# A change to a kernel

A Trainium2 kernel in raw Bass. Each change is traced through the code before it is run; then its result is given, and at the end why.

## The inputs

From the reference program:

~~~python
D_MODEL = 1024
BATCH = 1
SEQ = 512
DEPTH = 1
DEC_BATCH = 8
DEC_SEQ = 8
PAST_LEN = 512
PAGE_SIZE = 128
D_MIX = D_MODEL
C_POOL = D_MIX // 2
POOL_WINDOWS = (2, 4, 8, 16)
POOL_GC = C_POOL // len(POOL_WINDOWS)
POOL_HIST = max(POOL_WINDOWS) - 1
D_ATT = D_MIX - C_POOL
HEAD_DIM = 64
N_HEADS = D_ATT // HEAD_DIM
IDX_HEADS = 8
IDX_DIM = 64
TOPK_MAX = 256
N_BUCKETS = 32
MAX_DISTANCE = 128
D_FF = 4 * D_MODEL
Q_BLOCK = 128
EPS = 1e-6
OFF_Q = C_POOL
OFF_K = OFF_Q + D_ATT
OFF_V = OFF_K + D_ATT
OFF_QI = OFF_V + D_ATT
OFF_KI = OFF_QI + IDX_HEADS * IDX_DIM
OFF_WI = OFF_KI + IDX_DIM
D_IN = OFF_WI + IDX_HEADS
kernel_name = "hybrid_pool_dsa_decoder_step"
_drawn_inputs = setup_inputs
def setup_inputs(seed: int = 0) -> dict:
    key = jax.random.key(seed)
    ks = jax.random.split(key, 24)
    f32 = jnp.float32
    n_pages = PAST_LEN // PAGE_SIZE
    n_phys = (DEC_BATCH * n_pages * 5) // 4
    nrm = lambda k, shape, s: jax.random.normal(k, shape, f32) * s
    page_table = jax.random.permutation(ks[0], n_phys)[:DEC_BATCH * n_pages]
    page_table = page_table.reshape(DEC_BATCH, n_pages).astype(jnp.int32)
    return {
        "x_prompt": nrm(ks[1], (BATCH, SEQ, D_MODEL), 1.0),
        "x_sample": nrm(ks[2], (DEC_BATCH, DEC_SEQ, D_MODEL), 1.0),
        "cache_k": nrm(ks[3], (DEPTH, n_phys, PAGE_SIZE, N_HEADS, HEAD_DIM), 1.0),
        "cache_v": nrm(ks[4], (DEPTH, n_phys, PAGE_SIZE, N_HEADS, HEAD_DIM), 1.0),
        "cache_kidx": nrm(ks[5], (DEPTH, n_phys, PAGE_SIZE, IDX_DIM), 1.0),
        "state_pool": nrm(ks[6], (DEPTH, DEC_BATCH, POOL_HIST, C_POOL), 1.0),
        "page_table": page_table,
        "c_prompt": nrm(ks[7], (BATCH, D_MODEL), 1.0),
        "c_sample": nrm(ks[8], (DEC_BATCH, D_MODEL), 1.0),
        "rel_bias": nrm(ks[9], (N_BUCKETS, N_HEADS), 0.5),
        "ada_w": nrm(ks[10], (DEPTH, D_MODEL, 6 * D_MODEL), 0.3 * D_MODEL ** -0.5),
        "ada_b": nrm(ks[11], (DEPTH, 6 * D_MODEL), 0.02),
        "ln1_pre": 1.0 + nrm(ks[12], (DEPTH, D_MODEL), 0.05),
        "ln1_post": 1.0 + nrm(ks[13], (DEPTH, D_MODEL), 0.05),
        "ln2_pre": 1.0 + nrm(ks[14], (DEPTH, D_MODEL), 0.05),
        "ln2_post": 1.0 + nrm(ks[15], (DEPTH, D_MODEL), 0.05),
        "w_in": nrm(ks[16], (DEPTH, D_MODEL, D_IN), D_MODEL ** -0.5),
        "pool_w": nrm(ks[17], (DEPTH, len(POOL_WINDOWS), POOL_GC, POOL_GC), POOL_GC ** -0.5),
        "pool_scale": 1.0 + nrm(ks[18], (DEPTH, C_POOL), 0.1),
        "w_out": nrm(ks[19], (DEPTH, D_MIX, D_MODEL), D_MIX ** -0.5),
        "w_ff1": nrm(ks[20], (DEPTH, D_MODEL, D_FF), D_MODEL ** -0.5),
        "w_ff2": nrm(ks[21], (DEPTH, D_FF, D_MODEL), D_FF ** -0.5),
    }
def setup_inputs(seed=0):
    import zlib
    import numpy as np
    out = dict(_drawn_inputs(seed))
    spreads = {}
    factors = {'ln1_post': 3.843, 'ln2_pre': 3.854, 'ln2_post': 4.048}
    for name, (base, spread) in spreads.items():
        noise = np.random.default_rng([zlib.crc32(name.encode()), seed]).standard_normal(out[name].shape)
        drawn = base * np.exp(spread * noise) if base else spread * noise
        out[name] = __import__('jax').numpy.asarray(drawn.astype(out[name].dtype))
    for name, factor in factors.items():
        out[name] = (out[name] * factor).astype(out[name].dtype)
    return out
~~~

## The kernel

This version passes the check below. Parts that the changes do not touch are left out, as marked.

~~~python
from contextlib import ExitStack
import numpy as np
import concourse.bass as bass
from concourse import mybir
F32 = mybir.dt.float32
F32R = mybir.dt.float32r
I32 = mybir.dt.int32
ALU = mybir.AluOpType
ACT = mybir.ActivationFunctionType
AX_X = mybir.AxisListType.X
D = 1024
KC = D // 128
TP = 512
NT = TP // 128
DB, DS = 8, 8
TS = DB * DS
PAST, PAGE = 512, 128
NPG = PAST // PAGE
H, HD = 8, 64
# ... lines 20 to 49 left out
def constants():
# ... lines 51 to 60 left out
    for bp in range(4):
        for b2 in range(2):
            own[r // DS % 2 == b2, bp, 2 * bp + b2] = 1.0
# ... lines 64 to 81 left out
    for g, w in enumerate(WINDOWS):
# ... lines 83 to 94 left out
FILL = [*range(12, 20), *range(8, 12), *range(20, 24)]
def plan_pieces():
# ... lines 97 to 100 left out
    p += [("ada", i) for i in FILL]
# ... lines 102 to 106 left out
AT = {key: n for n, key in enumerate(PIECES)}
SPLIT = [n for n, key in enumerate(PIECES) if key[0] != "ada"]
NTH = {n: x for x, n in enumerate(SPLIT)}
POOL_LOW = (AT[("u", 0)], AT[("u", 1)])
BY_UNITS = SPLIT[NTH[AT[("w1", 4)]]:]
HI_NTH = {n: x for x, n in enumerate(n for n in SPLIT if n not in BY_UNITS)}
DVE_LOW = {n: x for x, n in enumerate(n for n in HI_NTH if n not in POOL_LOW)}
ADA_NTH = {key[1]: x for x, key in enumerate(key for key in PIECES if key[0] == "ada")}
# ... lines 115 to 122 left out
def plan_norms():
# ... lines 124 to 134 left out
    return {key: n for n, key in enumerate(squares)}, {key: n for n, key in enumerate(roots)}
# ... lines 136 to 138 left out
def plan_banks():
    use, count = {}, [0] * 8
    def take(key, bank):
        count[bank] += 1
        use[key] = (bank, count[bank])
    take("cT", 3)
    take("rowsT", 7)
    take(("ada", 1), 0), take(("ada", 5), 1), take(("ada", 3), 2), take(("ada", 7), 2)
    take(("modT", 0, 0), 3), take(("modT", 0, 1), 3)
    for kc in range(KC):
        take(("hT", 0, kc), 4 + (kc if kc < 4 else kc % 2))
    take(("hTS", 0), 3)
    for i in range(2):
        take(("qi", 2 * i), 6 * i), take(("qi", 2 * i + 1), 6 * i + 1), take(("qiR", i), 2), take(("qiS", i), 2)
    take("ki", 0), take("kw", 1), take("kiR", 2), take("kiS", 3), take("kiwi", 4)
    take("wiT", 4), take("wiR", 5)
    take("biasrow", 6)
    for t in range(1, NT):
        for h in range(H):
            take(("ix", t, h), (3 if h // 2 % 2 == 0 else 6) + h % 2)
    for bp in range(4):
        take(("kxT", bp), 5)
        take(("ixS", bp), 6), take(("ixSn", bp), 7)
        if bp == 0:
            take("scS", 3), take("scSn", 4)
    take("hist", 5)
    for kind, i in (("k", 0), ("k", 1), ("q", 0), ("u", 0), ("u", 1), ("q", 1)):
        take((kind, 2 * i), 0), take((kind, 2 * i + 1), 1), take((kind + "R", i), 2), take((kind + "S", i), 2)
    for g in range(NG):
        take(("uo", g), 3 + g % 2)
    for t in range(NT + 1):
        take(("kout", t), 5 + t % 3)
    for t in range(NT + 1):
        take(("v", t), 3 + t)
    for g in range(NG):
        take(("pm", g), g % 2), take(("pmS", g), 2)
    for n in range(NT * H + 4):
        if n < NT * H:
            take(("lg", n), 3 + n % 2)
        if n >= 5 and n % 2 == 1:
            take(("pv", (n - 5) // 2), 6 + n // 2 % 2)
        if 2 <= n <= NT * H + 1:
            take(("pT", n - 2), 5 if n % 2 else 2)
        if n >= 2 and n % 4 == 0 and n <= NT * H:
            take(("ada", FILL[n // 2 - 1]), n // 4 % 2)
        if n in MOD_AT:
            take(("modT", 1, MOD_AT.index(n)), (MOD_AT.index(n) + 1) % 2)
    for b in range(DB):
        for c in range(4):
            take(("KT", b, c), (4 * b + c) % 3)
    for bp in range(4):
        take(("lgS", bp), 3), take(("lgSn", bp), 4)
        take(("pTS", bp), 5), take(("pTSn", bp), 6)
        take(("pvR", bp), 7), take(("pvS", bp), 6)
    take(("gP", 0, 0), 0), take(("gP", 0, 1), 1), take(("gS", 0), 2)
    for nh in range(2):
        for t in range(NT + 1):
            take(("wo", nh, t), LATE_BANK[t] if nh else 3 + t)
    take(("hTS", 1), 3)
    for kc in range(KC):
        take(("hT", 1, kc), 4 - kc % 2)
    take(("gP", 1, 0), 5), take(("gP", 1, 1), 6), take(("gS", 1), 7)
    for f in range(QF):
        for i in range(4):
            p = 4 * f + i
            if f == 0:
                for u in range(4):
                    take(("w1", 2 * i + u // 2, u % 2), (4 * i + u) % 3)
                continue
            a, b, c, d = (0, 1, 3, 2) if p % 2 == 0 else (4, 5, 7, 6)
            take(("P1", p), a), take(("P6", p), b), take(("C11", p), a), take(("P67", p), b)
            take(("P5", p), c), take(("P4", p), d), take(("P53", p), c)
        for nh in range(2):
            for t in range(NT + 1):
                take(("w2", f, nh, t), LATE_BANK[t] if nh and f == QF - 1 else 3 + t)
    return use
USE = plan_banks()
PRODUCTS = ("P1", "P6", "C11", "P67", "P5", "P4", "P53")
MIXED = {"P5": 1, "P6": 2, "P67": 3, "P4": 4}
def plan_rooms():
    held, order = [None] * 8, []
    at = NTH[AT[("w1", 4)]] % NSPLIT * 4
    for k in range(4):
        held[at + k], held[(at + k + 4) % 8] = ("w2", 2), ("w2", 3)
    for n in SPLIT[NTH[AT[("w1", 4)]]:]:
# ... lines 224 to 226 left out
    for x, key in enumerate(order):
# ... lines 228 to 231 left out
UNIT_NO = {key: n + 1 for n, key in enumerate(UNITS)}
# ... lines 233 to 241 left out
def build_program(nc, a, o, spans):
    ctx = ExitStack()
    with ctx:
# ... lines 245 to 247 left out
        def sb(name, shape, dt=F32, stack=ctx):
            return stack.enter_context(nc.sbuf_tensor(name, shape, dt))
# ... lines 250 to 304 left out
        qiv_lo = sb("qiv_lo", [128, 4, TP], F32R, mix)
# ... lines 306 to 344 left out
        k_t = sb("k_t", [128, 2, 4, PAST], stack=dec)
# ... lines 346 to 349 left out
        q_pad = sb("q_pad", [128, 4, DB, 32], stack=dec)
# ... lines 351 to 388 left out
        S = Signals()
# ... lines 390 to 395 left out
        def full(eng, key):
            b, n = USE[key]
            eng.wait_ge(bank_full[b], n)
            return psum[b]
        def free(ins, key):
            ins.then_inc(bank_free[USE[key][0]], 1)
# ... lines 402 to 451 left out
        for n, (kind, i) in enumerate(PIECES):
# ... lines 453 to 465 left out
        N_AT = NT * H
# ... lines 467 to 504 left out
        def _(sp):
            def load_piece(n):
                kind, i = PIECES[n]
                before = [m for m in range(n) if raw_slot(m) == raw_slot(n)]
                if before and PIECES[before[-1]][0] == "ada":
                    ada_read(sp, PIECES[before[-1]][1])
                elif before:
                    low_done(sp, before[-1])
# ... lines 513 to 516 left out
                if kind == "ada":
                    x = 512 * (i // 2)
                    sp.dma_start(v, ada[:, half, x:x + 512]).then_inc(s, 16)
                elif kind == "v":
                    sp.dma_start(v, w_in[:, half, OFF_V:OFF_QI]).then_inc(s, 16)
                elif kind in COL0:
                    x = COL0[kind] + 256 * i
                    sp.dma_start(v, w_in[:, :, x:x + 256]).then_inc(s, 16)
                elif kind == "kiwi":
                    sp.dma_start(v[:, :, 0:64], w_in[:, :, OFF_KI:OFF_WI]).then_inc(s, 16)
                    sp.dma_start(v[:, :, 64:128], w_in[:, :, OFF_KI:OFF_WI]).then_inc(s, 16)
                    sp.dma_start(v[:, :, 128:136], w_in[:, :, OFF_WI:D_IN]).then_inc(s, 16)
                elif kind == "poolw":
                    sp.dma_start(v, a["pool_w"][0].rearrange("g p n -> p g n")).then_inc(s, 16)
                elif kind == "wo":
                    nh = i // 2
                    sp.dma_start(v, w_o[:, half, 512 * nh:512 * nh + 512]).then_inc(s, 16)
                elif kind == "w1":
                    sp.dma_start(v, w_1[:, :, 256 * i:256 * i + 256]).then_inc(s, 16)
                else:
                    f, nh, k = i // 4, i % 4 // 2, 4 * (i % 2)
                    sp.dma_start(v, w_2[:, 8 * f + k:8 * f + k + 4, 512 * nh:512 * nh + 512]).then_inc(s, 16)
            sp.dma_start(c_in[0:1, :], a["c_prompt"]).then_inc(S["c_in_landed"], 16)
            sp.dma_start(c_in[1:9, :], a["c_sample"]).then_inc(S["c_in_landed"], 16)
            sp.dma_start(cst[:], a["consts"]).then_inc(S["consts_in"], 16)
            sp.dma_start(x_in[:, 0:NT, :], xp).then_inc(S["x_landed"], 16)
            sp.dma_start(x_in[0:TS, NT, :], xs).then_inc(S["x_landed"], 16)
            for n in range(AT[("k", 0)]):
                load_piece(n)
            page = []
            sp.wait_ge(S["table_in"], 16)
            for n in range(AT[("k", 0)], AT[("ada", 12)] + 2):
                load_piece(n)
                for i in range(len(page), min(len(page) + 4, DB * NPG)):
                    page.append(sp.value_load(table[0:1, i:i + 1], min_val=0, max_val=ck.shape[0] - 1))
            def load_page(b, g, cache, rooms, landed):
                x = b % len(rooms)
                sp.dma_start(rooms[x][:, g, :], cache[bass.ds(page[b * NPG + g], 1)].rearrange("o p n -> (o p) n"))\
                    .then_inc(landed[x], 16)
            def load_pages(b, cache, rooms, landed):
                for g in range(NPG):
                    load_page(b, g, cache, rooms, landed)
            sp.wait_ge(S["pool_lo"], NG)
            for n in range(AT[("ada", 12)] + 2, AT[("wo", 0)]):
                load_piece(n)
                x = n - AT[("ada", 12)] - 2
                if x < 2 * NPG:
                    load_page(x // NPG, x % NPG, ck, k_rooms, k_page_in)
            full(sp, ("lg", N_AT - 2))
            full(sp, ("lg", N_AT - 1))
            load_pages(2, ck, k_rooms, k_page_in)
            for b in range(2):
                load_pages(b, cv, v_rooms, v_page_in)
            full(sp, ("KT", 0, 3))
            load_pages(3, ck, k_rooms, k_page_in)
            for b in (4, 5):
                full(sp, ("KT", b - 3, 3))
                load_pages(b, ck, k_rooms, k_page_in)
            load_pages(2, cv, v_rooms, v_page_in)
            full(sp, ("KT", 3, 3))
            load_pages(6, ck, k_rooms, k_page_in)
            full(sp, ("pv", N_AT // 2 - 1))
            load_pages(3, cv, v_rooms, v_page_in)
            full(sp, ("pvR", 0))
            full(sp, ("KT", 4, 3))
            load_pages(7, ck, k_rooms, k_page_in)
            for b in (4, 5):
                load_pages(b, cv, v_rooms, v_page_in)
            load_piece(AT[("wo", 0)])
            full(sp, ("pvR", 1))
            for b in (6, 7):
                load_pages(b, cv, v_rooms, v_page_in)
            load_piece(AT[("wo", 1)])
            for n in range(AT[("wo", 0)] + 2, len(PIECES)):
                load_piece(n)
            yp = o["y_p"][0].rearrange("(t p) d -> p t d", p=128)
            ys = o["y_s"].rearrange("b t d -> (b t) d")
            for j, t in enumerate(LATE):
                for nh in range(2):
                    s = slice(512 * nh, 512 * nh + 512)
                    sp.wait_ge(S["y_ok"], 2 * j + nh + 1)
                    if t < NT:
                        sp.dma_start(yp[:, t, s], x_res[:, t, s]).then_inc(S["y_out"], 16)
                    else:
                        sp.dma_start(ys[:, s], x_res[0:TS, t, s]).then_inc(S["y_out"], 16)
            sp.wait_ge(S["y_out"], 16 * 2 * (NT + 1))
        @block.gpsimd
        def _(pool):
            link = Chain(pool, pool_chain)
# ... lines 606 to 629 left out
            pool.dma_start(toep[:, :, :], bass.AP(tensor=dram_shifts.tensor, offset=127, ap=[[383, 128], [128 * 384, H], [1, 256]]))\
                .then_inc(S["toep_in"], 16)
            for h in range(H):
                pool.dma_start(toep_s[16 * h:16 * h + 16, :],
                               bass.AP(tensor=dram_shifts.tensor, offset=128 * 384 * h + 127, ap=[[0, 2], [383, DS], [1, 136]]))\
                    .then_inc(S["toep_in"], 16)
# ... lines 636 to 671 left out
            for t in range(NT):
# ... lines 673 to 676 left out
                if t == 0:
                    pool.wait_ge(S["toep_in"], 16 * (1 + H))
# ... lines 679 to 695 left out
            evacuated(pool, ("lg", N_AT - 2))
            evacuated(pool, ("lg", N_AT - 1))
# ... lines 698 to 700 left out
            link(nc.gpsimd.memset(q_pad[:], 0.0))
            for hh in range(2):
                for b2 in range(2):
                    for c in range(4):
                        r, x = slice(64 * hh, 64 * hh + 64), 16 * hh + DS * b2
                        nc.gpsimd.tensor_copy(q_pad[r, c, b2::2, x:x + DS],
                                              q_s[r, c, :].rearrange("p (b y t) -> p y b t", b=4, y=2)[:, b2])\
# ... lines 708 to 725 left out
        def _(pe):
# ... lines 727 to 740 left out
            def mm(out, lhsT, rhs, start, stop):
                return nc.tensor.matmul(out, lhsT, rhs, start=start, stop=stop, skip_group_check=True)
# ... lines 743 to 752 left out
            def modulation(i):
                n = AT[("ada", i)]
                pe.wait_ge(raw_landed[raw_slot(n)], landed_at[n])
                r = raw_piece(n).rearrange("p (c n) -> p c n", c=4)
                if i % 2 == 0:
                    mod_bank[0] = claim(("ada", i + 1))
                out = mod_bank[0]
                for k4 in range(4):
                    last = mm(out[32 * k4:32 * k4 + 32, :], c_pad[:, 4 * (i % 2) + k4, :], r[:, k4, :],
                              i % 2 == 0, i % 2 == 1)
                if i % 2:
                    done(last, ("ada", i))
                else:
                    last.then_inc(S["ada_half"], 1)
# ... lines 767 to 785 left out
            modulation(0)
            keep_busy(5, 1)
            modulation(1)
# ... lines 789 to 791 left out
            modulation(4)
            keep_busy(5, 1)
            modulation(5)
# ... lines 795 to 801 left out
            modulation(2)
# ... lines 803 to 858 left out
            def index_queries():
                hi0, lo0, both0 = piece("qi", 0)
                outs0 = [claim(("qi", j)) for j in range(2)]
                for kc in range(4):
                    list(rows_chunk(outs0, hi0, lo0, kc))
                    if kc == 0:
                        modulation(3)
# ... lines 866 to 869 left out
                modulation(6)
                hi1, lo1, both1 = piece("qi", 1)
                outs1 = [claim(("qi", 2 + j)) for j in range(2)]
                for kc in range(4):
                    list(rows_chunk(outs1, hi1, lo1, kc))
                    if kc == 0:
                        modulation(7)
                    elif kc == 1:
                        done(turned_quarter(out, 3), ("modT", 0, 1))
                for kc in range(4, KC):
                    for j, last in enumerate(rows_chunk(outs0, hi0, lo0, kc)):
# ... lines 881 to 886 left out
                for kc in range(4, KC):
                    for j, last in enumerate(rows_chunk(outs1, hi1, lo1, kc)):
# ... lines 889 to 928 left out
            for b2 in range(2):
                last = mm(out[64 * b2:64 * b2 + 64, 0:TS], cc("heads", H), wi_t[:, :], True, True)
# ... lines 931 to 963 left out
            for bp in range(4):
# ... lines 965 to 967 left out
                for b2 in range(2):
                    r = slice(64 * b2, 64 * b2 + 64)
# ... lines 970 to 972 left out
                for b2 in range(2):
                    r, b = slice(64 * b2, 64 * b2 + 64), 2 * bp + b2
# ... lines 975 to 984 left out
                last1 = mm(sc[0:TS, :], wi_b[:, bp, :], rows[:, bp % 2, 0:PAST], bp == 0, bp == 3)
                last2 = mm(scn[0:TS, 0:DS], wi_b[:, bp, :], rows[:, bp % 2, PAST:LS], bp == 0, bp == 3)
                if bp == 3:
                    done(last1, "scS")
# ... lines 989 to 1080 left out
                done(turn(out[0:TS, 128:256], new_u[:, TS * g:TS * g + TS], 128), ("uo", g))
            def first_channels():
                evacuated(pe, ("u", 1))
                evacuated(pe, ("uS", 0))
                for g in range(2):
                    turn_channels(g)
            first_channels()
            project("q", 1)
            evacuated(pe, ("u", 3))
            evacuated(pe, ("uS", 1))
            for g in range(2, NG):
                turn_channels(g)
            turn_keys()
            def pool_maps(g):
                if g == NG:
                    return
                hi, lo, _ = piece("poolw", 0)
                pe.wait_ge(S["pool_lo"], g + 1)
                wh, wl = hi[:, g, :], lo[:, g, :]
                for key, cols in ((("pm", g), slice(0, TP)), (("pmS", g), slice(TP, TP + TS))):
                    out = claim(key)[:, 0:cols.stop - cols.start]
                    mm(out, wh, pt_hi[:, cols], True, False)
                    mm(out, wh, pt_lo[:, cols], False, False)
                    done(mm(out, wl, pt_hi[:, cols], False, True), key)
            by_token("v", 0, ("v",), act_hi, act_lo, act_s, between=pool_maps)
            evacuated(pe, ("q", 3))
            def turn_pages(b, blocks=range(4)):
                pe.wait_ge(k_page_in[b % 3], 16 * NPG * (b // 3 + 1))
                for c in blocks:
                    out = claim(("KT", b, c))
                    for g in range(NPG):
                        last = turn(out[:, 128 * g:128 * g + 128], k_rooms[b % 3][:, g, 128 * c:128 * c + 128], 128)
                    done(last, ("KT", b, c))
            for n in range(N_AT + 4):
                if n == N_AT + 3:
                    turn_pages(0, range(3))
                if n == 2:
                    evacuated(pe, ("pmS", NG - 1))
                    keep_busy(2, 2)
                if n < N_AT and n % 2 == 0:
                    t, c = n // H, n % H // 2
                    L = 128 * (t + 1)
                    two_heads([("lg", n), ("lg", n + 1)], q_hi, q_lo, lambda r, c: k_hi[r, c, 0:L],
                              lambda r, c: k_lo[r, c, 0:L], c, slice(128 * t, 128 * t + 128), L)
                if n >= 5 and n % 2 == 1:
                    p = (n - 5) // 2
                    t, c = 2 * p // H, 2 * p % H // 2
                    if p == 0:
                        evacuated(pe, ("v", NT - 1))
                    evacuated(pe, ("pT", 2 * p))
                    evacuated(pe, ("pT", 2 * p + 1))
                    out = claim(("pv", p))[:, 0:256].rearrange("p (x n) -> p x n", x=2)
                    v = slice(128 * c, 128 * c + 128)
                    for kb in range(t + 1):
                        ph, pl = pair_probs(turned_hi, p, kb), pair_probs(turned_lo, p, kb)
                        mm(out, qiv_hi[:, kb, v], ph, kb == 0, False)
                        mm(out, qiv_hi[:, kb, v], pl, False, False)
                        last = mm(out, qiv_lo[:, kb, v], ph, False, kb == t)
                    done(last, ("pv", p))
                if 2 <= n <= N_AT + 1:
                    m = n - 2
                    pe.wait_ge(S["probs_ok"], m + 1)
                    out = claim(("pT", m))
                    for kb in range(m // H + 1):
                        last = turn(out[:, 128 * kb:128 * kb + 128], probs[:, m % 3, 128 * kb:128 * kb + 128], 128)
                    done(last, ("pT", m))
                if 2 <= n <= N_AT and n % 2 == 0:
                    modulation(FILL[n // 2 - 1])
                if n in MOD_AT:
                    key = ("modT", 1, MOD_AT.index(n))
                    done(turned_quarter(claim(key), key[2], 12), key)
            turn_pages(0, range(3, 4))
            turn_pages(1)
            pe.wait_ge(S["padded"], 16)
            pe.wait_ge(S["chosen"], NT)
            evacuated(pe, ("kS", 1))
            def sample_logits(bp):
                out, new = claim(("lgS", bp)), claim(("lgSn", bp))
                ex = expand[:, 128 * bp:128 * bp + 128]
                mm(out[:, :], ex, score_s[:, 0:PAST], True, False)
                mm(new[:, 0:DS], ex, score_s[:, PAST:LS], True, False)
                for b2 in range(2):
                    for c in range(4):
                        b = 2 * bp + b2
                        evacuated(pe, ("KT", b, c))
                        last1 = mm(out[32 * c:32 * c + 32, :], q_pad[:, c, b, :], k_t[:, b2, c, :], False, b2 == 1)
                for b2 in range(2):
                    for c in range(4):
                        b = 2 * bp + b2
                        last2 = mm(new[32 * c:32 * c + 32, 0:DS], q_pad[:, c, b, :], k_s[:, c, b * DS:(b + 1) * DS], False, b2 == 1)
                done(last1, ("lgS", bp))
                done(last2, ("lgSn", bp))
            def turn_sample_probs(bp):
                pe.wait_ge(S["prob_new"], bp + 1)
                out = claim(("pTS", bp))
                for g in range(NPG):
                    last = turn(out[:, 128 * g:128 * g + 128], rows[:, bp % 2, 128 * g:128 * g + 128], 128)
                done(last, ("pTS", bp))
                done(turn(claim(("pTSn", bp))[0:64, 0:128], p_new[:, :], 128), ("pTSn", bp))
            def sample_values(bp):
                evacuated(pe, ("pTSn", bp))
                evacuated(pe, ("pTS", bp))
                out = claim(("pvR", bp))
                for b2 in range(2):
                    y = slice(128 * b2, 128 * b2 + 128)
                    room = (2 * bp + b2) % 4
                    pe.wait_ge(v_page_in[room], 16 * NPG * (bp // 2 + 1))
                    for g in range(NPG):
                        for c in range(4):
                            r, v = slice(32 * c, 32 * c + 32), slice(128 * c, 128 * c + 128)
                            mm(out[r, y], p_t[:, g, r], v_rooms[room][:, g, v], g == 0, False)
                    for c in range(4):
                        r, v = slice(32 * c, 32 * c + 32), slice(128 * c, 128 * c + 128)
                        last = mm(out[r, y], p_t[64:128, 4, r], v_s[:, v], False, True)
                done(last, ("pvR", bp))
            def turn_sample_output(bp):
                evacuated(pe, ("pvR", bp))
                out = claim(("pvS", bp))
                for b2 in range(2):
                    last = turn(out[:, 128 * b2:128 * b2 + 128], pv_rows[:, 128 * b2:128 * b2 + 128], 128)
                done(last, ("pvS", bp))
# ... lines 1202 to 1211 left out
            turn_pages(2)
            turn_pages(3)
            for bp in range(4):
# ... lines 1215 to 1220 left out
                if bp < 2:
                    turn_pages(2 * bp + 4)
                    turn_pages(2 * bp + 5)
# ... lines 1224 to 1232 left out
            evacuated(pe, ("pv", N_AT // 2 - 1))
# ... lines 1234 to 1320 left out
        def _(act):
# ... lines 1322 to 1328 left out
            def run(out, in_, func=ACT.Copy, **kw):
                return nc.scalar.activation(out, in_, func, **kw)
# ... lines 1331 to 1393 left out
            def modulation(i):
                out = full(act, ("ada", i))
                if i in (13, 9):
                    full(act, ("modT", 0, 1) if i == 13 else ("modT", 1, 3))
                x = 256 * (ADA_ROW[i] - 1)
                free(run(mod_rows[:, x:x + 512], out[:, :]), ("ada", i))
# ... lines 1400 to 1404 left out
            modulation(1)
            free(run(rows_t[:, :], full(act, "rowsT")[:, 0:52]), "rowsT")
            modulation(5)
            hi_until(AT[("qi", 0)] + 1)
            turned_hidden(0, range(4))
            modulation(3)
            hi_until(AT[("qi", 1)] + 1)
            modulation(7)
# ... lines 1413 to 1421 left out
            def qi_tail(i, out):
                for hh in range(2):
                    for b2 in range(2):
                        dst = qi_s[64 * b2:64 * b2 + 64].rearrange("p b (c x t) -> p x c b t", x=2, t=DS)
                        src = out[64 * hh:64 * hh + 64, 0:2 * TS].rearrange("p (c b y t) -> p y c b t", c=2, b=4, y=2)
                        ins = run(dst[:, hh, 2 * i:2 * i + 2], src[:, b2])
# ... lines 1428 to 1520 left out
            for g in range(2, NG):
                last_rows(g)
            for t in range(NT + 1):
                r = rows_of(t)
                n, ins = stage_copy(full(act, ("kout", t))[0:r, :], r)
                free(ins, ("kout", t))
                evacuated(act, ("kout", t))
                store(n, r, heads(o["k_p"][0, 0, 128 * t:128 * t + 128]) if t < NT
                      else o["k_s"][0].rearrange("b t h d -> (b t) (h d)"))
            q_tail(1, full(act, ("qS", 1)))
            hi_until(AT[("v", 1)] + 1)
            for g in range(NG):
                act.wait_ge(S["pooled"], g + 1)
                src = u_t[:, g, :]
                if g >= 1:
                    full(act, ("pmS", g - 1))
                run(pt_hi[:, 0:TP], src[:, 16:16 + TP])
                run(pt_hi[:, TP:TP + TS].rearrange("p (b t) -> p b t", b=DB),
                    src[:, 16 + TP:].rearrange("p (b s) -> p b s", b=DB)[:, :, SEG - DS:]).then_inc(S["pool_hi"], 1)
                if g == 0:
                    hi_until(AT[("poolw", 0)] + 1)
                    act.wait_ge(S["half_done"], 1)
                if g == 1:
                    run(tmp_s[:, :], full(act, ("v", NT))[TS:2 * TS, :]).then_inc(S["v_low_rows"], 1)
                out = full(act, ("v", g))
                run(qiv_hi[:, g, :], out[:, :])
                n, ins = stage_copy(out[:, :], 128)
                ins.then_inc(S["v_staged"], 1)
                act.wait_ge(S["v_staged"], g + 1)
                store(n, 128, heads(o["v_p"][0, 0, 128 * g:128 * g + 128]))
                for key, dst in ((("pm", g), act_hi[:, g, :]), (("pmS", g), act_s[:, g, 0:TS])):
                    out = full(act, key)
                    n = dst.shape[1]
# ... lines 1554 to 1560 stand in the diff
                        t, h = m // H, m % H
                        r = slice(64 * (h % 2), 64 * (h % 2) + 64)
                        run(act_hi[r, 4 + h // 2, 128 * t:128 * t + 128], head_output(out, m)).then_inc(S["o_hi"], 1)
                if n < N_AT:
                    L = 128 * (n // H + 1)
                    evacuated(act, ("lg", n))
                    run(probs[:, n % 3, 0:L], probs[:, n % 3, 0:L], ACT.Exp, bias=soft[:, n % 3, 1:2], scale=-1.0,
                        accum_out=soft[:, n % 3, 2:3]).then_inc(S["exps"], 1)
# ... lines 1569 to 1594 stand in the diff
                    accum_out=soft[:, bp % 2, 2:3]).then_inc(S["exp_s"], 1)
            keep_keys(2, 0)
            sample_exp(0)
            keep_keys(2, 2)
            keep_keys(3, 0), keep_keys(3, 2)
            for bp in range(4):
                out = full(act, ("pTS", bp))
                if bp >= 1:
                    full(act, ("pvR", bp - 1))
                free(run(p_t[:, 0:4, :], out[:, :].rearrange("p (g n) -> p g n", g=NPG)), ("pTS", bp))
                free(run(p_t[64:128, 4, :], full(act, ("pTSn", bp))[0:64, 0:128]), ("pTSn", bp))
                if bp < 3:
                    sample_exp(bp + 1)
                if bp >= 1:
                    full(act, ("pvS", bp - 1))
                free(run(pv_rows[:, :], full(act, ("pvR", bp))[:, 0:256]), ("pvR", bp))
                if bp < 2:
                    for b in (2 * bp + 4, 2 * bp + 5):
                        keep_keys(b, 0), keep_keys(b, 2)
                out = full(act, ("pvS", bp))
                for hh in range(2):
                    run(sample_rows(hh, 16 * bp), turned_out(out, hh)).then_inc(S["os_hi"], 1)
                if bp == 2:
                    hi_until(AT[("wo", 0)] + 1)
            def keep_tokens(kind, f, nh, copy, low, last_piece):
                for t in range(NT):
                    if copy:
                        free(run(out_t[:, t, 512 * nh:512 * nh + 512], full(act, (kind, *f, nh, t))[:, :]), (kind, *f, nh, t))
                out = full(act, (kind, *f, nh, NT))
                if low >= 1:
                    prev = ("wo", 0, NT) if low == 1 else ("wo", 1, NT) if low == 2 else ("w2", (low - 3) // 2, (low - 3) % 2, NT)
                    evacuated(act, prev)
                run(half_s[:, :], out[TS:2 * TS, :]).then_inc(S["low_rows"], 1)
# ... lines 1628 to 1733 left out
        def _(dve):
# ... lines 1735 to 1860 left out
            for b2 in range(2):
                r = slice(64 * b2, 64 * b2 + 64)
                w0 = wi_b[r, :, DS * b2:DS * b2 + DS]
                diag = bass.AP(tensor=w0.tensor, offset=w0.offset, ap=[list(w0.ap[0]), [64 + 2 * DS, 4], [1, DS]])
                ins = nc.vector.tensor_tensor(diag, out[r, 0:TS].rearrange("p (b y t) -> p y b t", b=4, y=2)[:, b2],
                                              cc("step")[r].rearrange("p (b y t) -> p y b t", b=4, y=2)[:, b2], ALU.mult)
# ... lines 1867 to 1917 left out
            some_rounds(4)
            q_low(1)
            some_rounds(5)
            lo_until(AT[("q", 0)] + 3)
            free(nc.vector.tensor_copy(score_s[:, 0:PAST], full(dve, "scS")[0:TS, :]), "scS")
            free(nc.vector.tensor_tensor(score_s[:, PAST:LS], full(dve, "scSn")[0:TS, 0:DS], cc("newmask", TS), ALU.add), "scSn")
            evacuated(dve, "scS")
            evacuated(dve, "scSn")
            for i in range(2):
                some_rounds(10)
                lo_until(AT[("u", i)] + 3)
            for c in (2, 3):
                some_rounds(1)
                q_low(c)
            lo_until(AT[("q", 1)] + 3)
            lo_until(AT[("v", 1)] + 1)
            some_rounds(9)
            lo_until(AT[("poolw", 0)] + 1)
            for g in range(NG):
                dve.wait_ge(S["pool_hi"], g + 1)
                src = u_t[:, g, :]
                minus(pt_lo[:, 0:TP], src[:, 16:16 + TP], pt_hi[:, 0:TP])
                minus(pt_lo[:, TP:TP + TS].rearrange("p (b t) -> p b t", b=DB),
                      src[:, 16 + TP:].rearrange("p (b s) -> p b s", b=DB)[:, :, SEG - DS:],
                      pt_hi[:, TP:TP + TS].rearrange("p (b t) -> p b t", b=DB)).then_inc(S["pool_lo"], 1)
                dve.wait_ge(S["v_staged"], g + 1)
                free(minus(qiv_lo[:, g, :], full(dve, ("v", g))[:, :], qiv_hi[:, g, :]), ("v", g))
                if g == 1:
                    dve.wait_ge(S["v_low_rows"], 1)
                    free(nc.vector.tensor_tensor(v_s, full(dve, ("v", NT))[0:TS, :], tmp_s[:, :], ALU.add), ("v", NT))
                sc = rows_t[:, 16 + g:17 + g]
                dve.wait_ge(S["mixed_hi"], 2 * g + 1)
# ... lines 1950 to 1956 stand in the diff
                    evacuated(dve, ("modT", 1, g))
                    if g == 3:
                        scale_gains(1)
                if n < N_AT:
                    L = 128 * (n // H + 1)
                    out = full(dve, ("lg", n))
                    dve.wait_ge(S["near_ok"], n + 1)
                    if n >= 3:
                        full(dve, ("pT", n - 3))
                    free(nc.vector.tensor_tensor_reduce(probs[:, n % 3, 0:L], out[:, 0:L], near[:, n % 2, 0:L], -1.0, ABOVE,
                                                        ALU.add, ALU.min, soft[:, n % 3, 1:2]), ("lg", n))
                if 3 <= n <= N_AT + 2:
                    m = n - 3
                    L = 128 * (m // H + 1)
                    dve.wait_ge(S["pt_hi_ok"], m + 1)
                    free(minus(turned_lo[:, m % 3, 0:L], full(dve, ("pT", m))[:, 0:L], turned_hi[:, m % 3, 0:L]), ("pT", m))
                if 1 <= n <= N_AT:
                    m = n - 1
                    L = 128 * (m // H + 1)
                    dve.wait_ge(S["exps"], m + 1)
                    link(nc.vector.reciprocal(soft[:, m % 3, 3:4], soft[:, m % 3, 2:3]))
                    nc.vector.tensor_scalar(probs[:, m % 3, 0:L], probs[:, m % 3, 0:L], soft[:, m % 3, 3:4], None,
                                            ALU.mult).then_inc(S["probs_ok"], 1)
                if n >= 6 and n % 2 == 0:
                    for m in (n - 6, n - 5):
                        t, h = m // H, m % H
                        r = slice(64 * (h % 2), 64 * (h % 2) + 64)
                        tok = slice(128 * t, 128 * t + 128)
                        dve.wait_ge(S["o_hi"], m + 1)
                        ins = minus(act_lo[r, 4 + h // 2, tok], head_output(full(dve, ("pv", m // 2)), m),
                                    act_hi[r, 4 + h // 2, tok])
                    free(ins, ("pv", m // 2))
# ... lines 1989 to 2003 stand in the diff
                if bp >= 2:
                    full(dve, ("pTSn", bp - 2))
                far = LS - 136
                link(nc.vector.tensor_tensor_reduce(rows[:, bp % 2, 0:far], out[:, 0:far], zero1[:, :].to_broadcast([128, far]),
                                                    -1.0, ABOVE, ALU.add, ALU.min, s[:, 2:3]))
                free(nc.vector.tensor_tensor_reduce(rows[:, bp % 2, far:PAST], out[:, far:PAST], toep_s[:, 0:PAST - far],
                                                    -1.0, s[:, 2:3], ALU.add, ALU.min, s[:, 3:4]), ("lgS", bp))
                evacuated(dve, ("lgS", bp))
                free(nc.vector.tensor_tensor_reduce(rows[:, bp % 2, PAST:LS], full(dve, ("lgSn", bp))[:, 0:DS],
                                                    toep_s[:, PAST - far:136], -1.0, s[:, 3:4], ALU.add, ALU.min, s[:, 1:2]), ("lgSn", bp))
            def sample_probs(bp):
                s = soft[:, bp % 2, :]
                dve.wait_ge(S["exp_s"], bp + 1)
                link(nc.vector.reciprocal(s[:, 3:4], s[:, 2:3]))
                link(nc.vector.tensor_scalar(rows[:, bp % 2, 0:LS], rows[:, bp % 2, 0:LS], s[:, 3:4], None, ALU.mult))
                if bp >= 1:
                    full(dve, ("pTSn", bp - 1))
                nc.vector.tensor_tensor(p_new[:, :].rearrange("p (b t) -> p b t", b=DB),
                                        rows[:, bp % 2, PAST:LS].unsqueeze(1).to_broadcast([128, DB, DS]),
# ... lines 2023 to 2038 stand in the diff
                    ins = minus(sample_rows(hh, TS + 16 * bp), turned_out(out, hh), sample_rows(hh, 16 * bp))
                free(ins, ("pvS", bp))
                if bp == 2:
                    lo_until(AT[("wo", 0)] + 1)
            def gates(k):
                dve.wait_ge(S["gain_in"], 16 * (k + 1))
                for j in range(2):
                    s = slice(512 * j, 512 * j + 512)
                    free(nc.vector.tensor_tensor(gate_p[:, s], full(dve, ("gP", k, j))[:, :], ln_post[:, s], ALU.mult), ("gP", k, j))
                    r = slice(TS * j, TS * j + TS)
                    ins = nc.vector.tensor_tensor(gate_s[:, s], full(dve, ("gS", k))[r, :], ln_post[r, s], ALU.mult)
                free(ins, ("gS", k))
                evacuated(dve, ("gP", k, 1))
                evacuated(dve, ("gS", k))
            gates(0)
            def left_means(k):
                x = (NT + 1) * (k // 2)
                dve.wait_ge(S["squares"], SQUARE[k, NT, 0] + 1)
                nc.vector.tensor_scalar(mean_left[:, x:x + NT + 1], ss_left[:, x:x + NT + 1], 1.0 / D, EPS,
                                        ALU.mult, ALU.add).then_inc(S["half_mean"], 1)
            def residual(k, t, y, s):
                r = rows_of(t)
                x = (NT + 1) * k + t
                return nc.vector.scalar_tensor_tensor(x_res[0:r, t, s], y, rstd[0:r, x:x + 1], x_res[0:r, t, s],
                                                      ALU.mult, ALU.add)
            def sum_rows(nh):
                s = slice(512 * nh, 512 * nh + 512)
                dve.wait_ge(S["low_rows"], nh + 1)
                free(nc.vector.tensor_tensor(out_t[0:TS, NT, s], full(dve, ("wo", nh, NT))[0:TS, :], half_s[:, :], ALU.add),
                     ("wo", nh, NT))
            def gate_rows(k, nh):
                s = slice(512 * nh, 512 * nh + 512)
# ... lines 2071 to 2224 left out
            for j, t in enumerate(LATE):
# ... lines 2226 to 2257 left out
~~~

## The check

Each version is built for the chip and then run in the instruction-level simulator with its race detector on. The run must end, and the outputs must be finite and agree with the reference within bounds. A version can fail by a data race, a semaphore race, a deadlock, NaN or inf, wrong values, a read of memory that it has not written, or a refusal by the build. The simulator fills memory that was never written with NaN and refuses most reads of bytes that still belong to an earlier tile. The race detector takes semaphore waits and drains, with what follows from them, as order. Queue order serves between TensorE's matmuls and transposes, except in the row-tile case below; on another engine it does not order a compute instruction's write after an earlier compute instruction's read, whatever the distance. It also counts as data races, when nothing orders them, two engines on one PSUM bank and 32-partition quadrant, reads included; two matmuls from different row tiles of one tiling mode into one bank and quadrant; and two Pool instructions in which different Q7 cores both read or both write the same 16 partitions, the cores being counted from each operand's start partition. A wait on an engine's compute instruction covers its earlier compute instructions. Most reads of SBUF or PSUM bytes last written under another tensor's name are refused, padding included.

## Change 1, to the kernel above

~~~diff
--- before.py
+++ after.py
@@ -1554,7 +1554,14 @@
                     run(dst, out[:, 0:n], scale=rows_t[:, 16 + g:17 + g]).then_inc(S["mixed_hi"], 1)
             hi_until(AT[("v", 1)] + 3)
             run(soft[:, 0, 0:1], zero1[:, :], ACT.Exp)
+            def keep_keys(b, c):
+                out = full(act, ("KT", b, c))
+                if b >= 2:
+                    full(act, ("lgS", b // 2 - 1))
+                free(run(k_t[:, b % 2, c, :], out[:, :]), ("KT", b, c))
             for n in range(N_AT + 5):
+                if n == N_AT + 4:
+                    keep_keys(0, 0), keep_keys(0, 2)
                 if n >= 6 and n % 2 == 0:
                     out = full(act, ("pv", (n - 6) // 2))
                     for m in (n - 6, n - 5):
@@ -1569,26 +1576,23 @@
                 if 2 <= n <= N_AT + 1:
                     m = n - 2
                     L = 128 * (m // H + 1)
-                    out = full(act, ("pT", m))
+                    out = None if n == N_AT + 1 else full(act, ("pT", m))
                     if m == 0:
                         for k in (staged[0], staged[0] + 1):
                             act.wait_ge(stage_out[k % 2], 16 * (k // 2))
+                    if n == N_AT + 1:
+                        modulation(FILL[-1])
+                        out = full(act, ("pT", m))
                     if m >= 3:
                         full(act, ("pv", (m - 3) // 2))
                     run(turned_hi[:, m % 3, 0:L], out[:, 0:L]).then_inc(S["pt_hi_ok"], 1)
                 if n == 0:
                     hi_until(AT[("poolw", 0)] + 3)
-                if 3 <= n <= N_AT + 1 and n % 2 == 1:
+                if 3 <= n <= N_AT - 1 and n % 2 == 1:
                     if FILL[(n - 3) // 2] % 2:
                         modulation(FILL[(n - 3) // 2])
             split[0] = AT[("wo", 0)]
-            def keep_keys(b, c):
-                out = full(act, ("KT", b, c))
-                if b >= 2:
-                    full(act, ("lgS", b // 2 - 1))
-                free(run(k_t[:, b % 2, c, :], out[:, :]), ("KT", b, c))
-            for b in range(2):
-                keep_keys(b, 0), keep_keys(b, 2)
+            keep_keys(1, 0), keep_keys(1, 2)
             def sample_exp(bp):
                 evacuated(act, ("lgSn", bp))
                 run(rows[:, bp % 2, 0:LS], rows[:, bp % 2, 0:LS], ACT.Exp, bias=soft[:, bp % 2, 1:2], scale=-1.0,
@@ -1950,7 +1954,15 @@
                 free(scaled_minus(act_lo[:, g, :], full(dve, ("pm", g))[:, :], sc, act_hi[:, g, :]), ("pm", g))
                 dve.wait_ge(S["mixed_hi"], 2 * g + 2)
                 free(scaled_minus(act_s[:, g, TS:2 * TS], full(dve, ("pmS", g))[:, 0:TS], sc, act_s[:, g, 0:TS]), ("pmS", g))
+            def keep_keys(b, c):
+                out = full(dve, ("KT", b, c))
+                if b >= 2:
+                    full(dve, ("lgS", b // 2 - 1))
+                free(nc.vector.tensor_copy(k_t[:, b % 2, c, :], out[:, :]), ("KT", b, c))
             for n in range(N_AT + 5):
+                if n == N_AT + 4:
+                    dve.wait_ge(S["toep_in"], 16 * (1 + H))
+                    keep_keys(0, 1)
                 if n - 1 in MOD_AT:
                     g = MOD_AT.index(n - 1)
                     free(add_bias(1, g, ("modT", 1, g)), ("modT", 1, g))
@@ -1989,15 +2001,8 @@
                 if n < N_AT:
                     some_rounds(1)
             split[0] = AT[("wo", 0)]
-            dve.wait_ge(S["toep_in"], 16 * (1 + H))
-            def keep_keys(b):
-                for c in (1, 3):
-                    out = full(dve, ("KT", b, c))
-                    if b >= 2:
-                        full(dve, ("lgS", b // 2 - 1))
-                    free(nc.vector.tensor_copy(k_t[:, b % 2, c, :], out[:, :]), ("KT", b, c))
-            keep_keys(0)
-            keep_keys(1)
+            keep_keys(0, 3)
+            keep_keys(1, 1), keep_keys(1, 3)
             def sample_peaks(bp):
                 out = full(dve, ("lgS", bp))
                 s = soft[:, bp % 2, :]
@@ -2023,16 +2028,16 @@
                                         cc("own")[:, DB * bp:DB * bp + DB].unsqueeze(2).to_broadcast([128, DB, DS]),
                                         ALU.mult).then_inc(S["prob_new"], 1)
             sample_peaks(0)
-            keep_keys(2)
+            keep_keys(2, 1), keep_keys(2, 3)
             sample_probs(0)
-            keep_keys(3)
+            keep_keys(3, 1), keep_keys(3, 3)
             for bp in range(4):
                 if bp < 3:
                     sample_peaks(bp + 1)
                     sample_probs(bp + 1)
                 if bp < 2:
-                    keep_keys(2 * bp + 4)
-                    keep_keys(2 * bp + 5)
+                    keep_keys(2 * bp + 4, 1), keep_keys(2 * bp + 4, 3)
+                    keep_keys(2 * bp + 5, 1), keep_keys(2 * bp + 5, 3)
                 out = full(dve, ("pvS", bp))
                 dve.wait_ge(S["os_hi"], 2 * bp + 2)
                 for hh in range(2):
~~~

### Trace

1. The hunks, in order.
 - ACT: `keep_keys` is defined before the attention loop. At `n == N_AT + 4`, `keep_keys(0, 0)` and `keep_keys(0, 2)` run first (banks 0 and 2, `k_t[:, 0, 0]` and `k_t[:, 0, 2]`).
 - ACT: at `n == N_AT + 1`, `modulation(FILL[-1])` moves before `full(act, ("pT", m))`, and the odd-n loop now stops at `N_AT - 1`.
 - ACT: after the loop only `keep_keys(1, 0), keep_keys(1, 2)` remain.
 - DVE: `keep_keys(b, c)` takes one block. At `n == N_AT + 4` the `toep_in` wait and `keep_keys(0, 1)` run first (bank 1).
 - DVE: the removed block leaves `keep_keys(0, 3)` and the two of page 1 after the loop.
 - DVE: the later calls are spelled out as c = 1 and c = 3.

2. Constants. N_AT = 4 * 8 = 32, so the loop ends at n = 36. FILL has 8 + 4 + 4 = 16 entries, and FILL[15] = 23 is odd.

3. Does the modulation move lose or repeat a bank read? Before, n = 33 gave FILL[(33-3)//2] = FILL[15] = 23. Now the odd loop ends at n = 31, with FILL[14] = 22, which is even and skipped. Piece 23 is therefore read once, at n = 33. PE issues it at n = 32 (`FILL[n // 2 - 1]`, bank 32//4%2 = 0) and issues pT 31 at n = 33, so the new ACT order is PE's own order. The branch `i in (13, 9)` does not apply to 23. `out` is assigned before `run(turned_hi...)`. This closes.

4. Can PE wait for ever? At n = 35 PE begins with `turn_pages(0, range(3))`.
 - KT(0,0) takes bank 0, freed of ada 23 by ACT at n = 33.
 - KT(0,1) takes bank 1, last held by an ada or modT that is freed earlier.
 - KT(0,2) takes bank 2, last held by pT 30, freed by DVE at n = 33.
 
 PE then issues pv 15, since (35-5)//2 = 15. That needs pT 30 and pT 31 evacuated, and DVE frees pT 31 at n = 34. None of these wait on n = 36 of ACT or DVE. KT(0,3) takes bank 0 and needs only the ACT free of KT(0,0). The `k_page_in[0]` count of 64 comes from the loads during the piece loop. No cycle appears.

5. Does the DVE `toep_in` wait at n = 36 add a cycle? Its count is 16 * 9 = 144, and Pool's own loop waits for the same count at `t == 0`. It is met long before n = 36.

6. Do block order and bank counts hold? ACT reads banks 0 and 2 while DVE reads bank 1, so there is no shared bank. KT(0,3) reuses bank 0 only after ACT's free. Page 1 gives banks (4+c)%3 = 1, 2, 0, 1, each claimed after the previous free, so every `bank_free` increment is ordered by the next claim. The c = 1, 3 calls cover the same blocks as the old loop. The `b >= 2` waits stay. Operands are fp32 PSUM reads and SBUF writes, legal on both engines.

7. Which waits did the early writes formerly stand behind? At n = 36 ACT formerly did `full(act, ("pv", 15))` through `(n - 6) // 2`, and only after the loop wrote `k_t`. DVE likewise did `full(dve, ("pv", m // 2))` and `o_hi` waits up to 32 before its own `k_t` write. Both now write `k_t[:, 0, ...]` after waiting only for `("KT", 0, c)`.

8. Does KT(0,c) full imply that pv 15 has finished reading? In PE's order the turns of KT(0,0..2) come at the top of n = 35, and pv 15 comes later in the same iteration. A full count of KT(0,2) therefore covers pv 14 and everything earlier, but not pv 15. Its matmuls can be running while ACT and DVE write `k_t`. KT(0,3) is turned after the loop, so `keep_keys(0, 3)` stays safe.

9. Do those matmuls touch the bytes of `k_t`? For p = 15, t = 30//8 = 3 and c = 30%8//2 = 3, so pv 15 reads `qiv_hi[:, kb, 384:512]` and `qiv_lo[:, kb, 384:512]` for kb = 0..3. `qiv_lo = sb("qiv_lo", [128, 4, TP], F32R, mix)` is 4*512*4 = 8192 bytes per partition in the stack `mix`. `k_t = sb("k_t", [128, 2, 4, PAST], stack=dec)` is 16384 bytes in another stack, `dec`. The lines that open and close the two stacks are left out, so the addresses cannot be added up.

10. What do the printed waits say of that overlap? SP puts `full(sp, ("pv", N_AT // 2 - 1))` ahead of loading `v_rooms` page 3, though no operand of that load is a pv result. Such a wait is needed where decode storage reuses what attention still reads. `q_pad`, also in `dec`, is zeroed by Pool only after the last logits are evacuated. Decode storage is thus plainly laid over storage of the attention phase, and the old placement of both `keep_keys` behind pv 15 agrees with `k_t` over `mix`.

11. What would the overlap mean? `k_t[:, 0, 0]`, `[:, 0, 1]` and `[:, 0, 2]` are 2048 bytes each, 6144 bytes in all. If they lie on `qiv_lo`, the writes hit rows kb that pv 15 reads at columns 384:512. The Trainium skill's overview states that engines run in parallel and that unsynchronised access to the same memory is a hazard. ACT or DVE against PE has no order here beyond the KT count of step 8.

12. Could another wait supply it? ACT at n = 35 does nothing with pv, as `n % 2 == 0` fails; its last pv wait is pv 14 at n = 34 (or through `(m - 3) // 2` = 14 at n = 33). DVE at n = 35 also has none. `toep_in` comes from Pool DMAs and says nothing of pv 15.

13. Weighing. The modulation move, bank counts, block lists and deadlock questions close. What remains open is the early `k_t` write against pv 15's reads. Every line that ordered them was bypassed, and the separate `mix` and `dec` stacks make the reuse likely, though the addresses are unseen. The forecast is a data race between the `k_t` copies at n = 36 and the last value matmuls. A pass would require `k_t` block 0 to lie clear of everything pv 15 reads.

Verdict before the run: it fails with a data race (chance of passing: 37 in 100).

### Result

The version read memory that it had not written, or went out of bounds.

~~~text
RuntimeError: Attempt to read data for sbuf tensor qiv_lo (id: 44) accessed memory that's potentially conflicting with
  - k_t (line 249, 
~~~

## Trying a fix

Step 8 found this fault: `pv` 15 still reads `qiv_lo` (id: 44) when the early copies write `k_t` (line 249). The refusal confirms the address overlap of step 9. Both engines need `pv` 15 complete before their first `k_t` write.

~~~diff
--- before.py
+++ after.py
@@ -1562,4 +1562,5 @@
             for n in range(N_AT + 5):
                 if n == N_AT + 4:
+                    full(act, ("pv", N_AT // 2 - 1))
                     keep_keys(0, 0), keep_keys(0, 2)
                 if n >= 6 and n % 2 == 0:
@@ -1963,4 +1964,5 @@
                 if n == N_AT + 4:
                     dve.wait_ge(S["toep_in"], 16 * (1 + H))
+                    full(dve, ("pv", N_AT // 2 - 1))
                     keep_keys(0, 1)
                 if n - 1 in MOD_AT:
~~~

The `pv` 15 count comes from its last matmul, so it orders all its reads before either engine writes `k_t`. PE needs nothing from n = 36 of ACT or DVE to reach it: `pT` 31 is freed at n = 34 and bank 7 at n = 32. The added waits change no counter. The remaining risk is another reader of storage under `k_t` in left-out lines, but the former order stood behind the same `pv` count. Chance of passing: 90 in 100.

The patched version passed the check.

The pass confirms that ordering page 0's early copies after `pv` 15 is enough; nothing was run on a chip. The patch cures the fault. It gives up any overlap of those three copies with `pv` 15, though they still precede both engines' reads of its result. Neither wait was tested alone, so which block needs one is unproven. Moving PE's `turn_pages(0, range(3))` behind `pv` 15 at n = 35 is another place to mend.

## Why change 1 failed

The rule is in the check: most reads of SBUF or PSUM bytes last written under another tensor's name are refused, and the matmul read of `qiv_lo` here is one of them. Before the change, ACT and DVE wrote page 0 only after the loop, behind their `full` waits for `("pv", 15)` at n = 36. Those waits kept `k_t` out of the shared storage until the last printed reads of `qiv_lo` were over.

On hardware the values could come out wrong: the Trainium skill's overview calls unsynchronised access to the same memory a real hazard, and keys would replace low parts of the values.

The trace in hindsight. Steps 7 to 12 reached the missing order; step 13 gave it the wrong kind of failure: "The forecast is a data race between the `k_t` copies at n = 36 and the last value matmuls." Step 8's "Its matmuls can be running while ACT and DVE write `k_t`" is true, but it is only one of two cases. It left out a write that lands before the reads are issued. The printed PE order showed that case: `turn_pages(0, range(3))` finishes KT(0,0), then turns two more blocks, each of four transposes, before the twelve matmuls of pv 15. A copy that waits only for KT(0,0) can therefore land before the read. The check's rule on bytes last written under another tensor's name then applies, since the names differ, and no step applied it. Steps 7, 8 and 12, which decide the order, hold. The patched version passed with only the two waits added, so the run showed no second fault.

To carry over. When a copy into storage that an earlier phase's tensor shares is hoisted above a wait for that phase's last reader, check whether the write can land before the reader even issues; if so, this check can report a refused read under another name rather than a race.
